# A change to a kernel

A Trainium2 kernel in Tile. Each change is traced through the code before it is run; then its result is given, and at the end why.

## The inputs

From the reference program:

~~~python
D_MODEL = 1024
BATCH = 1
SEQ = 1024
DEPTH = 2
CHUNK = 64
Q_BLOCK = 128
N_MIXERS = 2
N_A = (DEPTH + 1) // 2
N_B = DEPTH // 2
MLA_HEADS = 8
MLA_NOPE = 128
MLA_ROPE = 64
MLA_V = 128
MLA_Q_RANK = 384
MLA_KV_RANK = 256
MLA_IN = MLA_Q_RANK + MLA_KV_RANK + MLA_ROPE
ROPE_THETA = 10000.0
DIFF_HEADS = 8
DIFF_HEAD_DIM = 64
DIFF_V = 2 * DIFF_HEAD_DIM
DIFF_IN = 3 * DIFF_HEADS * 2 * DIFF_HEAD_DIM
D_FF = -(-8 * D_MODEL // (3 * 256)) * 256
ALPHA = (2 * DEPTH) ** 0.25
BETA = (8 * DEPTH) ** -0.25
LN_EPS = 1e-5
RMS_EPS = 1e-6
NEG_BIG = -1e30
kernel_name = "hybrid_mla_diffattn_deepnorm_encoder"
_drawn_inputs = setup_inputs
def setup_inputs(seed: int = 0) -> dict:
    key = jax.random.key(seed)
    ks = jax.random.split(key, 24)
    n = jax.random.normal
    f = jnp.float32
    d = D_MODEL
    return {
        "x": n(ks[0], (BATCH, SEQ, d), f),
        "mla_w_in": n(ks[1], (N_A, d, MLA_IN), f) * d ** -0.5,
        "mla_g_q": 1.0 + 0.02 * n(ks[2], (N_A, MLA_Q_RANK), f),
        "mla_g_kv": 1.0 + 0.02 * n(ks[3], (N_A, MLA_KV_RANK), f),
        "mla_w_uq": n(ks[4], (N_A, MLA_Q_RANK, MLA_HEADS * (MLA_NOPE + MLA_ROPE)), f) * MLA_Q_RANK ** -0.5,
        "mla_w_ukv": n(ks[5], (N_A, MLA_KV_RANK, MLA_HEADS * (MLA_NOPE + MLA_V)), f) * MLA_KV_RANK ** -0.5,
        "mla_w_o": n(ks[6], (N_A, MLA_HEADS * MLA_V, d), f) * (MLA_HEADS * MLA_V) ** -0.5 * BETA,
        "diff_w_in": n(ks[7], (N_B, d, DIFF_IN), f) * d ** -0.5,
        "diff_lam_q1": 0.1 * n(ks[8], (N_B, DIFF_HEAD_DIM), f),
        "diff_lam_k1": 0.1 * n(ks[9], (N_B, DIFF_HEAD_DIM), f),
        "diff_lam_q2": 0.1 * n(ks[10], (N_B, DIFF_HEAD_DIM), f),
        "diff_lam_k2": 0.1 * n(ks[11], (N_B, DIFF_HEAD_DIM), f),
        "diff_g_sub": 1.0 + 0.02 * n(ks[12], (N_B, DIFF_V), f),
        "diff_w_o": n(ks[13], (N_B, DIFF_HEADS * DIFF_V, d), f) * (DIFF_HEADS * DIFF_V) ** -0.5 * BETA,
        "ln_mix_g": 1.0 + 0.02 * n(ks[14], (DEPTH, d), f),
        "ln_mix_b": 0.02 * n(ks[15], (DEPTH, d), f),
        "ffn_w_gu": n(ks[16], (DEPTH, d, 2 * D_FF), f) * d ** -0.5,
        "ffn_w_down": n(ks[17], (DEPTH, D_FF, d), f) * D_FF ** -0.5 * BETA,
        "ln_ffn_g": 1.0 + 0.02 * n(ks[18], (DEPTH, d), f),
        "ln_ffn_b": 0.02 * n(ks[19], (DEPTH, d), f),
    }
def setup_inputs(seed=0):
    import zlib
    import numpy as np
    out = dict(_drawn_inputs(seed))
    spreads = {}
    factors = {'mla_g_q': 8.0, 'mla_g_kv': 8.0, 'diff_lam_k1': 8.0, 'diff_lam_q2': 8.0, 'diff_g_sub': 8.0}
    for name, (base, spread) in spreads.items():
        noise = np.random.default_rng([zlib.crc32(name.encode()), seed]).standard_normal(out[name].shape)
        drawn = base * np.exp(spread * noise) if base else spread * noise
        out[name] = __import__('jax').numpy.asarray(drawn.astype(out[name].dtype))
    for name, factor in factors.items():
        out[name] = (out[name] * factor).astype(out[name].dtype)
    return out
~~~

## The kernel

This version passes the check below. Parts that the changes do not touch are left out, as marked.

~~~python
import math
from contextlib import ExitStack
import concourse.bass as bass
import concourse.tile as tile
from concourse import mybir
from concourse._compat import with_exitstack
F32 = mybir.dt.float32
F32R = mybir.dt.float32r
AF = mybir.ActivationFunctionType
ALU = mybir.AluOpType
PSUM = bass.MemoryType.PSUM
DRAM = bass.MemoryType.DRAM
P = 128
S = 1024
D = 1024
NTB = S // P
KD = D // P
H = 8
RQ = 384
RKV = 256
NQ = RQ // P
NKV = RKV // P
ROPE = 64
DFF = 2816
NFF = DFF // P
ALPHA = 4.0 ** 0.25
LN_EPS = 1e-5
RMS_EPS = 1e-6
MLA_SCALE = float(192.0 ** -0.5)
# ... lines 30 to 32 left out
def trunk(
# ... lines 34 to 53 left out
    w_dn,
# ... lines 55 to 59 left out
    c_krope,
    c_bias_a,
    c_bias_b,
    out,
):
# ... lines 65 to 71 stand in the diff
    dr = ctx.enter_context(tc.tile_pool(name="dr", bufs=1, space=DRAM))
    ident = cp.tile([P, P], F32, tag="ident", name="ident")
    nc.sync.dma_start(ident, c_ident)
    mhalf = cp.tile([P, 2], F32, tag="mhalf", name="mhalf")
    V.memset(mhalf, -0.5)
    eps_rms = cp.tile([P, 1], F32, tag="eps", name="eps_rms")
    V.memset(eps_rms, RMS_EPS)
    def f32(t):
        return t.bitcast(F32)
    def big_tile(name, dt=F32R):
        return big.tile([P, 1024], dt, tag="big", name=name)
# ... lines 83 to 91 stand in the diff
    def load_w(src, cols, name, hi=None, lo=None):
        raw = wp.tile([P, 1024], F32, tag="wr", bufs=2, name=f"r_{name}")
        nc.sync.dma_start(raw[:, :cols], src)
        if hi is None:
            hi = wp.tile([P, 1024], F32R, tag="wh", name=f"h_{name}")
            lo = wp.tile([P, 1024], F32R, tag="wl", name=f"l_{name}")
        split_into(hi[:, :cols], lo[:, :cols], raw[:, :cols])
        return hi, lo
    def mm3(ps_out, pairs):
        n = len(pairs)
        for i, (lh, ll, rh, rl) in enumerate(pairs):
            T.matmul(ps_out, lh, rh, start=(i == 0), stop=False)
            T.matmul(ps_out, lh, rl, start=False, stop=False)
            T.matmul(ps_out, ll, rh, start=False, stop=(i == n - 1))
    def tr(ps_out, in_):
        T.transpose(ps_out, in_, ident)
# ... lines 108 to 111 left out
    def rstd_of(ssq, n, eps, scale, name):
        ve = small(f"ve_{name}", n)
        V.tensor_scalar(ve, ssq, scale, eps, ALU.mult, ALU.add)
        rs = small(f"rs_{name}", n)
        G.tensor_tensor(rs, ve, mhalf[:, :n], ALU.pow)
        return rs
    def layer_norm(z, sums, y, g, b, name):
# ... lines 119 to 121 left out
        A.activation(y, z, AF.Square, bias=nmu, scale=1.0, accum_out=ssq)
        rs = rstd_of(ssq, 1, LN_EPS, 1.0 / D, name)
# ... lines 124 to 126 left out
    def to_xT(y, xT, tb, name):
        hf, c = tb // 4, (tb % 4) * P
        pt = ps_s(f"xTp_{name}")
        for k in range(KD):
            tr(pt[:, k * P:(k + 1) * P], y[:, k * P:(k + 1) * P])
        pv = pt.rearrange("p (k t) -> p k t", k=KD)
        hi = xT[0][hf][:, :, c:c + P]
        lo = xT[1][hf][:, :, c:c + P]
        A.copy(hi, pv)
        V.tensor_tensor(lo, pv, f32(hi), ALU.subtract)
# ... lines 137 to 139 left out
                pool.tile([P, KD, 512], F32R, tag="xT", name=f"xT{p}{hf}_{name}", bufs=4)
# ... lines 141 to 144 left out
    def softmax_block(lp, q_pass, s_bias, i, scale, name):
        n = (i + 1) * P
        nb = 1 if n <= 512 else 2
        w = n // nb
        s = ps_s(f"s_{name}")
        for b in range(nb):
            for j, (lh, rh) in enumerate(q_pass):
                T.matmul(
                    s[:, b * 512:b * 512 + w],
                    lh,
                    rh[:, b * w:(b + 1) * w],
                    start=(j == 0),
                    stop=(j == len(q_pass) - 1),
                )
        l = lp.tile([P, 1024], F32, tag="l", name=f"l_{name}")
        mx = small(f"mx_{name}")
        sv = s.rearrange("p (b c) -> p b c", b=2)[:, :nb, :w]
        lv = l[:, :n].rearrange("p (b c) -> p b c", b=nb)
        bv = s_bias[:, 896 - P * i:1024].rearrange("p (b c) -> p b c", b=nb)
        V.tensor_tensor_reduce(lv, sv, bv, -scale, BIGF, ALU.add, ALU.min, mx)
        sm = small(f"sm_{name}")
        A.activation(l[:, :n], l[:, :n], AF.Exp, bias=mx, scale=-1.0, accum_out=sm)
# ... lines 167 to 201 stand in the diff
            b = bcast_row(pool, lnb, D, f"mb{layer}", "b")
            wo = []
# ... lines 204 to 216 stand in the diff
                oh = pool.tile([P, H, P], F32R, tag="oh", name=f"oh_{nm}")
                ol = pool.tile([P, H, P], F32R, tag="ol", name=f"ol_{nm}")
                A.copy(oh, of)
                V.tensor_tensor(ol, of, f32(oh), ALU.subtract)
# ... lines 221 to 227 stand in the diff
                    )
# ... lines 229 to 241 stand in the diff
                acc.append(a)
            chunks = [[2 * c, 2 * c + 1] for c in range(9)] + [[18, 19, 20, 21]]
            for ci, ch in enumerate(chunks):
                hs = []
                for f in ch:
                    nm = f"{layer}_{f}"
                    w = [load_w(w_gu[layer, f, kh], 1024, f"gu{nm}_{kh}") for kh in range(2)]
# ... lines 249 to 263 stand in the diff
                        c = slice(hf * 512, hf * 512 + 512)
# ... lines 265 to 272 stand in the diff
                    tcs = slice(tb * P, tb * P + P)
# ... lines 274 to 280 stand in the diff
                        ])
                        if last:
                            V.scalar_tensor_tensor(
                                acc[tb][:, c], acc[tb][:, c], 1.0, m, ALU.mult, ALU.add,
                                accum_out=sums[:, nh:nh + 1],
                            )
                        elif first:
                            V.scalar_tensor_tensor(acc[tb][:, c], acc[tb][:, c], ALPHA, m, ALU.mult, ALU.add)
# ... lines 289 to 299 stand in the diff
    V.tensor_scalar(gs, gs, 1.0 - LAMBDA_INIT, None, ALU.mult)
    ones = cp.tile([P, P], F32R, tag="ones", name="ones")
    nlam = cp.tile([P, 1], F32, tag="nlam", name="nlam")
    with tc.tile_pool(name="lam", bufs=1) as pool:
        ones_f = pool.tile([P, P], F32, tag="ones_f", name="ones_f")
        V.memset(ones_f, 1.0 / P)
        A.copy(ones, ones_f)
        lv = [bcast_row(pool, t, 64, f"lv{i}", f"lv{i}") for i, t in enumerate((lam_q1, lam_k1, lam_q2, lam_k2))]
        dots = pool.tile([P, 2], F32, tag="dots", name="dots")
        for i in range(2):
            V.tensor_tensor(lv[2 * i], lv[2 * i], lv[2 * i + 1], ALU.mult)
            V.tensor_reduce(dots[:, i:i + 1], lv[2 * i], mybir.AxisListType.X, ALU.add)
        A.activation(dots, dots, AF.Exp)
        V.tensor_tensor(nlam, dots[:, 1:2], dots[:, 0:1], ALU.subtract)
# ... lines 314 to 324 stand in the diff
        kt = pool.tile([P, NTB, P], F32, tag="kt", name="kt", bufs=1)
        nc.sync.dma_start(kt, c_krope)
        win = []
        xts = {}
        def load_x(tb):
            xt = pool.tile([P, D], F32, tag="x", name=f"x_{tb}")
            nc.sync.dma_start(xt, x[tb * P:(tb + 1) * P, :])
            xts[tb] = xt
        load_x(0)
        for k in range(KD):
            hi = pool.tile([P, 704], F32R, tag=f"wih{k}", name=f"wih{k}", bufs=1)
# ... lines 336 to 345 stand in the diff
                tr(pt[:, k * P:(k + 1) * P], xt[:, k * P:(k + 1) * P])
            xh = pool.tile([P, D], F32R, tag="xh", name=f"xh{tb}")
# ... lines 348 to 359 stand in the diff
            A.activation(junk[:, :256], hk[:, :256], AF.Square, accum_out=ssq[:, 1:2])
            ve = small(f"cve{tb}", 2)
            V.tensor_scalar(ve[:, 0:1], ssq[:, 0:1], 1.0 / RQ, RMS_EPS, ALU.mult, ALU.add)
            V.tensor_scalar(ve[:, 1:2], ssq[:, 1:2], 1.0 / RKV, RMS_EPS, ALU.mult, ALU.add)
# ... lines 364 to 371 stand in the diff
            V.tensor_tensor(rb[:, 0:32], hk[:, 288:320], kt[:, tb, 64:96], ALU.mult)
# ... lines 373 to 478 stand in the diff
    xT = ffn(xT, 0, xs_dr[0], xs_dr[1], ln_ffn_g[0], ln_ffn_b[0], xpool, False)
# ... lines 480 to 578 stand in the diff
def kernel(**inputs):
    import numpy as np
    import concourse.bacc as bacc
    from concourse.bass_utils import run_bass_kernel_spmd
# ... lines 583 to 586 left out
    w_uq = a["mla_w_uq"][0].reshape(NQ, P, H, 192)
    w_ukv = a["mla_w_ukv"][0].reshape(NKV, P, H, 256)
    w_a1 = np.concatenate(
        [
            w_uq[..., :128].transpose(2, 1, 0, 3).reshape(H, P, NQ * P),
            w_ukv[..., :128].transpose(2, 1, 0, 3).reshape(H, P, NKV * P),
# ... lines 593 to 597 left out
    w_a2 = np.concatenate([rope, uv], axis=2)
    wd = a["diff_w_in"][0].reshape(KD, P, 3, H, 128)
    w_b_qk = cc(wd[:, :, :2].transpose(3, 2, 1, 0, 4)).reshape(H, 2, P, KD * P)
    w_b_v = (
        wd[:, :, 2].reshape(2, 4, P, H // 2, 256).transpose(3, 0, 2, 1, 4).reshape(H // 2, 2, P, 1024)
    )
    gu = a["ffn_w_gu"].reshape(2, 2, 4, P, 2, NFF, P)
# ... lines 605 to 607 left out
    cos, sin = np.cos(ang).astype(f), np.sin(ang).astype(f)
# ... lines 609 to 646 left out
    dram, args = {}, []
# ... lines 648 to 656 left out
~~~

## The check

Each version is built for the chip and then run in the instruction-level simulator with its race detector on. The run must end, and the outputs must be finite and agree with the reference within bounds. A version can fail by a data race, a semaphore race, a deadlock, NaN or inf, wrong values, a read of memory that it has not written, or a refusal by the build. The simulator fills memory that was never written with NaN and refuses most reads of bytes that still belong to an earlier tile. Tile gives a tile its slot at its first write; tiles of one tag take their slots in the order in which the code first writes them, while other ready work may be reordered; a deadlock over slots is found when the kernel is built.

## Change 1, to the kernel above

~~~diff
--- before.py
+++ after.py
@@ -65,7 +65,7 @@
     nc = tc.nc
     V, A, G, T = nc.vector, nc.scalar, nc.gpsimd, nc.tensor
     cp = ctx.enter_context(tc.tile_pool(name="cp", bufs=1))
-    wp = ctx.enter_context(tc.tile_pool(name="wp", bufs=4))
+    wp = ctx.enter_context(tc.tile_pool(name="wp", bufs=3))
     big = ctx.enter_context(tc.tile_pool(name="big", bufs=12))
     sp = ctx.enter_context(tc.tile_pool(name="sp", bufs=8))
     ps = ctx.enter_context(tc.tile_pool(name="ps", bufs=1, space=PSUM))
@@ -83,9 +83,11 @@
     def ps_s(name):
         return ps.tile([P, 1024], F32, tag="s", bufs=2, name=name)
     def ps_m(name):
-        return ps.tile([P, 512], F32, tag="m", bufs=4, name=name)
+        return ps.tile([P, 512], F32, tag="m", bufs=2, name=name)
+    def ps_t(name):
+        return ps.tile([P, 512], F32, tag="t", bufs=2, name=name)
     def small(name, n=1):
-        return sp.tile([P, 2], F32, tag="small", name=name, bufs=20)[:, :n]
+        return sp.tile([P, 2], F32, tag="small", name=name, bufs=22)[:, :n]
     def split_into(hi, lo, raw):
         A.copy(hi, raw)
         G.tensor_tensor(lo, raw, f32(hi), ALU.subtract)
@@ -167,35 +169,49 @@
         r = small(f"r_{name}")
         V.reciprocal(r, sm)
         return l, r
-    def pv_group(ptp, ls, g, v_of, name):
+    def transpose_block(ptp, pts, l, i, name):
+        qc = (i % 2) * P
+        for jq in range(i // 4 + 1):
+            nj = min(4, i + 1 - 4 * jq)
+            if i % 2 == 0:
+                hi = ptp.tile([P, 4, 256], F32R, tag="pth", name=f"pth_{name}_{jq}")
+                lo = ptp.tile([P, 4, 256], F32R, tag="ptl", name=f"ptl_{name}_{jq}")
+                pts[jq] = (hi, lo)
+            hi, lo = pts[jq]
+            pt = ps_t(f"pt_{name}_{jq}")
+            for jj in range(nj):
+                j = 4 * jq + jj
+                tr(pt[:, jj * P:(jj + 1) * P], l[:, j * P:(j + 1) * P])
+            src = pt[:, :nj * P].rearrange("p (j q) -> p j q", j=nj)
+            hv, lv = hi[:, :nj, qc:qc + P], lo[:, :nj, qc:qc + P]
+            A.copy(hv, src)
+            V.tensor_tensor(lv, src, f32(hv), ALU.subtract)
+    def pv_group(pts, g, v_of, name):
         po = ps_m(f"o_{name}")
-        for jp in range(g + 1):
-            diag = jp == g
-            pt = ps_m(f"pt_{name}_{jp}")
-            ln = 384 if diag else 512
-            for jj in range(2):
-                j = 2 * jp + jj
-                for qq in range(2):
-                    if diag and jj == 1 and qq == 0:
-                        continue
-                    c = jj * 256 + qq * P - (P if diag and jj == 1 else 0)
-                    tr(pt[:, c:c + P], ls[qq][:, j * P:(j + 1) * P])
-            hi = ptp.tile([P, 512], F32R, tag="pth", name=f"pth_{name}_{jp}")
-            lo = ptp.tile([P, 512], F32R, tag="ptl", name=f"ptl_{name}_{jp}")
-            A.copy(hi[:, :ln], pt[:, :ln])
-            V.tensor_tensor(lo[:, :ln], pt[:, :ln], f32(hi[:, :ln]), ALU.subtract)
-            for jj in range(2):
-                j = 2 * jp + jj
-                vh, vl = v_of(j)
-                if diag and jj == 1:
-                    oc, pc = slice(P, 256), slice(256, 384)
-                else:
-                    oc, pc = slice(0, 256), slice(jj * 256, jj * 256 + 256)
-                last = j == 2 * g + 1
-                T.matmul(po[:, oc], vh, hi[:, pc], start=(j == 0), stop=False, skip_group_check=True)
-                T.matmul(po[:, oc], vh, lo[:, pc], start=False, stop=False, skip_group_check=True)
-                T.matmul(po[:, oc], vl, hi[:, pc], start=False, stop=last, skip_group_check=True)
+        nj = 2 * g + 2
+        for j in range(nj):
+            hi, lo = pts[j // 4]
+            vh, vl = v_of(j)
+            c = slice(P, 256) if j == nj - 1 else slice(0, 256)
+            first, last = j == 0, j == nj - 1
+            for a, b, st, sp_ in ((vh, hi, first, False), (vh, lo, False, False), (vl, hi, False, last)):
+                T.matmul(po[:, c], a, b[:, j % 4, c], start=st, stop=sp_, skip_group_check=True)
         return po
+    def attention(score, turn, mix, fill, la):
+        blocks = [(h, i) for h in range(H) for i in range(NTB)]
+        for fn in fill.get(-1, ()):
+            fn()
+        for b in range(la):
+            score(*blocks[b])
+        for b, (h, i) in enumerate(blocks):
+            if b and i % 2 == 0:
+                mix(blocks[b - 1][0], blocks[b - 1][1] // 2)
+            if b + la < len(blocks):
+                score(*blocks[b + la])
+            turn(h, i)
+            for fn in fill.get(b, ()):
+                fn()
+        mix(H - 1, 3)
     def out_proj(xpool, w_o, o_dram, x_src, x_dst, lng, lnb, xT, layer):
         with tc.tile_pool(name=f"op{layer}", bufs=2) as pool:
             g = bcast_row(pool, lng, D, f"mg{layer}", "g")
@@ -204,13 +220,15 @@
             for h in range(H):
                 if h < 6:
                     hi, lo = big_tile(f"woh{layer}_{h}"), big_tile(f"wol{layer}_{h}")
-                    load_w(w_o[h], 1024, f"wo{layer}_{h}", hi, lo)
                 else:
-                    hi, lo = load_w(w_o[h], 1024, f"wo{layer}_{h}")
+                    hi = pool.tile([P, D], F32R, tag=f"wh{h}", name=f"woh{layer}_{h}", bufs=1)
+                    lo = pool.tile([P, D], F32R, tag=f"wl{h}", name=f"wol{layer}_{h}", bufs=1)
+                load_w(w_o[h], 1024, f"wo{layer}_{h}", hi, lo)
                 wo.append((hi, lo))
+            ys = []
             for tb in range(NTB):
                 nm = f"a{layer}_{tb}"
-                of = pool.tile([P, H, P], F32, tag="of", name=f"of_{nm}")
+                of = pool.tile([P, H, P], F32, tag="of", name=f"of_{nm}", bufs=1)
                 nc.sync.dma_start(of, o_dram[:, :, tb * P:(tb + 1) * P].rearrange("h p q -> p h q"))
                 z = pool.tile([P, D], F32, tag="z", name=f"z_{nm}")
                 nc.sync.dma_start(z, x_src[tb * P:(tb + 1) * P, :])
@@ -221,7 +239,7 @@
                 sums = small(f"sum_{nm}", 2)
                 for nh in range(2):
                     c = slice(nh * 512, nh * 512 + 512)
-                    m = ps_m(f"zp_{nm}_{nh}")
+                    m = (ps_m if nh == 0 else ps_t)(f"zp_{nm}_{nh}")
                     mm3(m, [(oh[:, h, :], ol[:, h, :], wo[h][0][:, c], wo[h][1][:, c]) for h in range(H)])
                     V.scalar_tensor_tensor(
                         z[:, c], z[:, c], ALPHA, m, ALU.mult, ALU.add, accum_out=sums[:, nh:nh + 1]
@@ -229,13 +247,16 @@
                 y = pool.tile([P, D], F32, tag="y", name=f"y_{nm}")
                 layer_norm(z, sums, y, g, b, nm)
                 nc.sync.dma_start(x_dst[tb * P:(tb + 1) * P, :], y)
-                to_xT(y, xT, tb, nm)
+                ys.append(y)
+                if tb:
+                    to_xT(ys[tb - 1], xT, tb - 1, f"a{layer}_{tb - 1}")
+            to_xT(ys[-1], xT, NTB - 1, f"a{layer}_{NTB - 1}")
     def ffn(xT, layer, x_src, x_dst, lng, lnb, xpool, last_layer):
         new = None
         with tc.tile_pool(name=f"ff{layer}", bufs=2) as pool:
             g = bcast_row(pool, lng, D, f"fg{layer}", "g")
             b = bcast_row(pool, lnb, D, f"fb{layer}", "b")
-            acc = []
+            acc, ys = [], []
             for tb in range(NTB):
                 a = pool.tile([P, D], F32, tag="acc", name=f"acc{layer}_{tb}", bufs=8)
                 nc.sync.dma_start(a, x_src[tb * P:(tb + 1) * P, :])
@@ -249,15 +270,15 @@
                     hh, hl = big_tile(f"hh{nm}"), big_tile(f"hl{nm}")
                     for hf in range(2):
                         s = ps_s(f"gu{nm}_{hf}")
-                        for gu in range(2):
-                            prs = []
-                            for k in range(KD):
+                        for k in range(KD):
+                            for gu in range(2):
                                 wc = slice((k % 4) * 256 + gu * P, (k % 4) * 256 + gu * P + P)
-                                prs.append((
-                                    w[k // 4][0][:, wc], w[k // 4][1][:, wc],
-                                    xT[0][hf][:, k, :], xT[1][hf][:, k, :],
-                                ))
-                            mm3(s[:, gu * 512:(gu + 1) * 512], prs)
+                                o = s[:, gu * 512:(gu + 1) * 512]
+                                wh, wl = w[k // 4][0][:, wc], w[k // 4][1][:, wc]
+                                xh, xl = xT[0][hf][:, k, :], xT[1][hf][:, k, :]
+                                T.matmul(o, wh, xh, start=(k == 0), stop=False)
+                                T.matmul(o, wh, xl, start=False, stop=False)
+                                T.matmul(o, wl, xh, start=False, stop=(k == KD - 1))
                         t = pool.tile([P, 512], F32, tag="sg", name=f"sg{nm}_{hf}", bufs=3)
                         A.activation(t, s[:, :512], AF.Silu)
                         V.tensor_tensor(t, t, s[:, 512:], ALU.mult)
@@ -265,8 +286,14 @@
                         A.copy(hh[:, c], t)
                         V.tensor_tensor(hl[:, c], t, f32(hh[:, c]), ALU.subtract)
                     hs.append((hh, hl))
-                wd = [load_w(w_dn[layer, f], 1024, f"wd{layer}_{f}") for f in ch]
                 first, last = ci == 0, ci == len(chunks) - 1
+                wd = []
+                for q, f in enumerate(ch):
+                    if last and q < 3:
+                        wd.append(load_w(w_dn[layer, f], 1024, f"wd{layer}_{f}"))
+                    else:
+                        t = big_tile(f"wdh{layer}_{f}"), big_tile(f"wdl{layer}_{f}")
+                        wd.append(load_w(w_dn[layer, f], 1024, f"wd{layer}_{f}", *t))
                 if last and not last_layer:
                     new = new_xT(xpool, f"f{layer}")
                 for tb in range(NTB):
@@ -274,7 +301,7 @@
                     sums = small(f"fs{layer}_{tb}", 2) if last else None
                     for nh in range(2):
                         c = slice(nh * 512, nh * 512 + 512)
-                        m = ps_m(f"dn{layer}_{ci}_{tb}_{nh}")
+                        m = (ps_m if nh == 0 else ps_t)(f"dn{layer}_{ci}_{tb}_{nh}")
                         mm3(m, [
                             (hs[q][0][:, tcs], hs[q][1][:, tcs], wd[q][0][:, c], wd[q][1][:, c])
                             for q in range(len(ch))
@@ -289,11 +316,14 @@
                         else:
                             V.tensor_tensor(acc[tb][:, c], acc[tb][:, c], m, ALU.add)
                     if last:
-                        y = pool.tile([P, D], F32, tag="y", name=f"fy{layer}_{tb}")
+                        y = pool.tile([P, D], F32, tag="y", name=f"fy{layer}_{tb}", bufs=3)
                         layer_norm(acc[tb], sums, y, g, b, f"f{layer}_{tb}")
                         nc.sync.dma_start(x_dst[tb * P:(tb + 1) * P, :], y)
-                        if not last_layer:
-                            to_xT(y, new, tb, f"f{layer}_{tb}")
+                        ys.append(y)
+                        if not last_layer and tb:
+                            to_xT(ys[tb - 1], new, tb - 1, f"f{layer}_{tb - 1}")
+            if not last_layer:
+                to_xT(ys[-1], new, NTB - 1, f"f{layer}_{NTB - 1}")
         return new
     gs = cp.tile([P, 1], F32, tag="gs", name="gs")
     nc.sync.dma_start(gs, g_sub)
@@ -314,11 +344,16 @@
         V.tensor_scalar(nlam, nlam, -LAMBDA_INIT, None, ALU.add)
     o_dr = [dr.tile([H, P, S], F32, name=f"o_dr{l}") for l in range(2)]
     xs_dr = [dr.tile([S, D], F32, name=f"xs_dr{l}") for l in range(3)]
-    cqh = [big_tile(f"cqh{k}") for k in range(NQ)]
-    cql = [big_tile(f"cql{k}") for k in range(NQ)]
-    ckh = [big_tile(f"ckh{k}") for k in range(NKV)]
-    ckl = [big_tile(f"ckl{k}") for k in range(NKV)]
+    cpair = [
+        [[big_tile(f"c{p}{k}{hf}").rearrange("p (k t) -> p k t", k=2) for hf in range(2)] for k in range(2)]
+        for p in range(2)
+    ]
+    clast = [big_tile(f"cl{p}") for p in range(2)]
     kr1, kr2 = big_tile("kr1"), big_tile("kr2")
+    def lat(p, k, t0, n):
+        if k < 4:
+            return cpair[p][k // 2][t0 // 512][:, k % 2, t0 % 512:t0 % 512 + n]
+        return clast[p][:, t0:t0 + n]
     with tc.tile_pool(name="a0", bufs=2) as pool:
         gq = bcast_row(pool, g_q, RQ, "gq", "gq")
         gk = bcast_row(pool, g_kv, RKV, "gk", "gk")
@@ -336,10 +371,8 @@
             lo = pool.tile([P, 704], F32R, tag=f"wil{k}", name=f"wil{k}", bufs=1)
             load_w(w_in_a[k], 704, f"win{k}", hi, lo)
             win.append((hi, lo))
-        for tb in range(NTB):
-            tcs = slice(tb * P, tb * P + P)
-            if tb:
-                load_x(tb)
+        xs = {}
+        def turn_x(tb):
             xt = xts[tb]
             pt = ps_s(f"xp{tb}")
             for k in range(KD):
@@ -348,12 +381,16 @@
             xl = pool.tile([P, D], F32R, tag="xl", name=f"xl{tb}")
             A.copy(xh, pt)
             V.tensor_tensor(xl, pt, f32(xh), ALU.subtract)
-            hq, hk = ps_m(f"hq{tb}"), ps_m(f"hk{tb}")
-            for o, c in ((hq[:, :384], slice(0, 384)), (hk[:, :320], slice(384, 704))):
-                mm3(o, [
-                    (xh[:, k * P:(k + 1) * P], xl[:, k * P:(k + 1) * P], win[k][0][:, c], win[k][1][:, c])
-                    for k in range(KD)
-                ])
+            xs[tb] = (xh, xl)
+        def latents(tb):
+            xh, xl = xs[tb]
+            hq, hk = ps_m(f"hq{tb}"), ps_t(f"hk{tb}")
+            for k in range(KD):
+                kc = slice(k * P, (k + 1) * P)
+                wh, wl = win[k]
+                for lh, w, st, sp_ in ((xh, wh, k == 0, False), (xh, wl, False, False), (xl, wh, False, k == KD - 1)):
+                    T.matmul(hq[:, :384], lh[:, kc], w[:, 0:384], start=st, stop=sp_)
+                    T.matmul(hk[:, :320], lh[:, kc], w[:, 384:704], start=st, stop=sp_)
             junk = pool.tile([P, 384], F32, tag="junk", name=f"junk{tb}")
             ssq = small(f"ssq{tb}", 2)
             A.activation(junk, hq[:, :384], AF.Square, accum_out=ssq[:, 0:1])
@@ -364,8 +401,6 @@
             rs = small(f"crs{tb}", 2)
             G.tensor_tensor(rs, ve, mhalf, ALU.pow)
             cn = pool.tile([P, 768], F32, tag="cn", name=f"cn{tb}")
-            V.scalar_tensor_tensor(cn[:, :384], hq[:, :384], rs[:, 0:1], gq, ALU.mult, ALU.mult)
-            V.scalar_tensor_tensor(cn[:, 384:640], hk[:, :256], rs[:, 1:2], gk, ALU.mult, ALU.mult)
             ra = pool.tile([P, 64], F32, tag="ra", name=f"ra{tb}")
             rb = pool.tile([P, 64], F32, tag="rb", name=f"rb{tb}")
             V.tensor_tensor(ra, hk[:, 256:320], kt[:, tb, 0:64], ALU.mult)
@@ -373,106 +408,151 @@
             V.tensor_tensor(rb[:, 32:64], hk[:, 256:288], kt[:, tb, 96:128], ALU.mult)
             V.tensor_tensor(cn[:, 640:704], ra, rb, ALU.add)
             V.tensor_tensor(cn[:, 704:768], ra, rb, ALU.add)
+            V.scalar_tensor_tensor(cn[:, :384], hq[:, :384], rs[:, 0:1], gq, ALU.mult, ALU.mult)
+            V.scalar_tensor_tensor(cn[:, 384:640], hk[:, :256], rs[:, 1:2], gk, ALU.mult, ALU.mult)
+            return cn
+        def turn_c(tb, cn):
+            hf, c, tcs = tb // 4, slice((tb % 4) * P, (tb % 4) * P + P), slice(tb * P, tb * P + P)
             pc = ps_s(f"cp{tb}")
             for k in range(6):
                 tr(pc[:, k * P:(k + 1) * P], cn[:, k * P:(k + 1) * P])
-            dst = [(cqh[k], cql[k]) for k in range(NQ)] + [(ckh[k], ckl[k]) for k in range(NKV)] + [(kr1, kr2)]
-            for k, (hi, lo) in enumerate(dst):
-                A.copy(hi[:, tcs], pc[:, k * P:(k + 1) * P])
-                V.tensor_tensor(lo[:, tcs], pc[:, k * P:(k + 1) * P], f32(hi[:, tcs]), ALU.subtract)
+            for k in range(2):
+                src = pc[:, k * 256:(k + 1) * 256].rearrange("p (k t) -> p k t", k=2)
+                hi, lo = cpair[0][k][hf][:, :, c], cpair[1][k][hf][:, :, c]
+                A.copy(hi, src)
+                V.tensor_tensor(lo, src, f32(hi), ALU.subtract)
+            for src, hi, lo in (
+                (pc[:, 512:640], clast[0][:, tcs], clast[1][:, tcs]),
+                (pc[:, 640:768], kr1[:, tcs], kr2[:, tcs]),
+            ):
+                A.copy(hi, src)
+                V.tensor_tensor(lo, src, f32(hi), ALU.subtract)
+        for tb in range(NTB):
+            if tb:
+                load_x(tb)
+        turn_x(0)
+        prev = None
+        for tb in range(NTB):
+            if tb + 1 < NTB:
+                turn_x(tb + 1)
+            if prev is not None:
+                turn_c(tb - 1, prev)
+            prev = latents(tb)
+        turn_c(NTB - 1, prev)
     with ExitStack() as st:
         pool = st.enter_context(tc.tile_pool(name="a1", bufs=2))
         lp = st.enter_context(tc.tile_pool(name="a1l", bufs=4))
-        ptp = st.enter_context(tc.tile_pool(name="a1p", bufs=5))
+        ptp = st.enter_context(tc.tile_pool(name="a1p", bufs=3))
         cos = pool.tile([P, S], F32, tag="cos", name="cos", bufs=1)
         nc.sync.dma_start(cos, c_cos)
         sin = pool.tile([P, S], F32, tag="sin", name="sin", bufs=1)
         nc.sync.dma_start(sin, c_sin)
         ba = pool.tile([P, S], F32, tag="ba", name="ba", bufs=1)
         nc.sync.dma_start(ba, c_bias_a)
-        vt, qr = {}, {}
-        def proj_pair(pr):
-            wh, wl = load_w(w_a2[pr], 896, f"wa2_{pr}")
-            for hf in range(2):
-                hs = slice(hf * 512, hf * 512 + 512)
-                m = ps_m(f"qr{pr}_{hf}")
-                mm3(m, [(wh[:, k * P:k * P + P], wl[:, k * P:k * P + P], cqh[k][:, hs], cql[k][:, hs])
-                        for k in range(NQ)])
-                ra = pool.tile([P, 512], F32, tag="qra", name=f"qra{pr}_{hf}", bufs=1)
-                rb = pool.tile([P, 512], F32, tag="qrb", name=f"qrb{pr}_{hf}", bufs=1)
-                V.tensor_tensor(ra, m, cos[:, hs], ALU.mult)
-                for a, b in ((0, 32), (32, 0), (64, 96), (96, 64)):
-                    V.tensor_tensor(rb[a:a + 32, :], m[b:b + 32, :], sin[b:b + 32, hs], ALU.mult)
-                G.tensor_tensor(ra, ra, rb, ALU.add)
-                q0 = pool.tile([P, 512], F32R, tag="qr0", name=f"qr0_{pr}_{hf}", bufs=3)
-                q1 = pool.tile([P, 512], F32R, tag="qr1", name=f"qr1_{pr}_{hf}", bufs=3)
-                A.copy(q0[0:64, :], ra[0:64, :])
-                V.tensor_tensor(q0[64:128, :], ra[0:64, :], f32(q0[0:64, :]), ALU.subtract)
-                A.copy(q1[64:128, :], ra[64:128, :])
-                V.tensor_tensor(q1[0:64, :], ra[64:128, :], f32(q1[64:128, :]), ALU.subtract)
-                qr[2 * pr, hf] = q0
-                qr[2 * pr + 1, hf] = q1
-            for tb in range(NTB):
-                tcs = slice(tb * P, tb * P + P)
-                m = ps_m(f"v{pr}_{tb}")
-                mm3(m[:, :256], [
-                    (ckh[k][:, tcs], ckl[k][:, tcs],
-                     wh[:, 384 + k * 256:640 + k * 256], wl[:, 384 + k * 256:640 + k * 256])
-                    for k in range(NKV)
-                ])
-                vh = pool.tile([P, 256], F32R, tag="vh", name=f"vh{pr}_{tb}", bufs=12)
-                vl = pool.tile([P, 256], F32R, tag="vl", name=f"vl{pr}_{tb}", bufs=12)
-                A.copy(vh, m[:, :256])
-                V.tensor_tensor(vl, m[:, :256], f32(vh), ALU.subtract)
-                vt[pr, tb] = (vh, vl)
-        def proj_head(h):
-            wh, wl = load_w(w_a1[h], 640, f"wa1_{h}")
-            kh = pool.tile([P, S], F32R, tag="kh", name=f"kh{h}")
-            kl = pool.tile([P, S], F32R, tag="kl", name=f"kl{h}")
-            qn = []
-            for hf in range(2):
-                hs = slice(hf * 512, hf * 512 + 512)
-                m = ps_m(f"qn{h}_{hf}")
-                mm3(m, [(wh[:, k * P:k * P + P], wl[:, k * P:k * P + P], cqh[k][:, hs], cql[k][:, hs])
-                        for k in range(NQ)])
-                qh = pool.tile([P, 512], F32R, tag="qh", name=f"qh{h}_{hf}", bufs=3)
-                ql = pool.tile([P, 512], F32R, tag="ql", name=f"ql{h}_{hf}", bufs=3)
-                A.copy(qh, m)
-                V.tensor_tensor(ql, m, f32(qh), ALU.subtract)
-                qn.append((qh, ql))
-                m = ps_m(f"kn{h}_{hf}")
-                mm3(m, [(wh[:, (3 + k) * P:(4 + k) * P], wl[:, (3 + k) * P:(4 + k) * P], ckh[k][:, hs], ckl[k][:, hs])
-                        for k in range(NKV)])
-                A.copy(kh[:, hs], m)
-                V.tensor_tensor(kl[:, hs], m, f32(kh[:, hs]), ALU.subtract)
-            return qn, kh, kl
-        def attn_a(h, prj):
-            qn, kh, kl = prj
-            for g in range(4):
-                ls = []
-                for i in (2 * g, 2 * g + 1):
-                    hf, c = i // 4, slice((i % 4) * P, (i % 4) * P + P)
-                    qh, ql = qn[hf][0][:, c], qn[hf][1][:, c]
-                    qq = qr[h, hf][:, c]
-                    l, r = softmax_block(
-                        lp, [(qh, kh), (qh, kl), (ql, kh), (qq, kr1), (qq, kr2)], ba, i, MLA_SCALE, f"a{h}_{i}"
-                    )
-                    n = (i + 1) * P
-                    G.tensor_scalar(l[:, :n], l[:, :n], r, 1.0, ALU.mult, ALU.mult)
-                    ls.append(l)
-                hc = slice((h % 2) * P, (h % 2) * P + P)
-                po = pv_group(ptp, ls, g, lambda j: (vt[h // 2, j][0][:, hc], vt[h // 2, j][1][:, hc]), f"a{h}_{g}")
-                ob = pool.tile([P, 256], F32, tag="ob", name=f"ob{h}_{g}")
-                A.copy(ob, po[:, :256])
-                nc.sync.dma_start(o_dr[0][h, :, g * 256:(g + 1) * 256], ob)
-        proj_pair(0)
-        prj = proj_head(0)
-        for h in range(H):
-            attn_a(h, prj)
-            if h + 1 < H:
-                if h % 2 == 1:
-                    proj_pair((h + 1) // 2)
-                prj = proj_head(h + 1)
+        vt, qr, qn, kn, wts, lt, pts = {}, {}, {}, {}, {}, {}, {}
+        def q_rope(pr, hf):
+            if hf == 0:
+                wts["p", pr] = load_w(w_a2[pr], 896, f"wa2_{pr}")
+            wh, wl = wts["p", pr]
+            t0 = hf * 512
+            hs = slice(t0, t0 + 512)
+            m = ps_m(f"qr{pr}_{hf}")
+            mm3(m, [(wh[:, k * P:k * P + P], wl[:, k * P:k * P + P], lat(0, k, t0, 512), lat(1, k, t0, 512))
+                    for k in range(NQ)])
+            ra = pool.tile([P, 512], F32, tag="qra", name=f"qra{pr}_{hf}", bufs=1)
+            rb = pool.tile([P, 512], F32, tag="qrb", name=f"qrb{pr}_{hf}", bufs=1)
+            V.tensor_tensor(ra, m, cos[:, hs], ALU.mult)
+            for a, b in ((0, 32), (32, 0), (64, 96), (96, 64)):
+                V.tensor_tensor(rb[a:a + 32, :], m[b:b + 32, :], sin[b:b + 32, hs], ALU.mult)
+            G.tensor_tensor(ra, ra, rb, ALU.add)
+            q0 = pool.tile([P, 512], F32R, tag="qr0", name=f"qr0_{pr}_{hf}", bufs=3)
+            q1 = pool.tile([P, 512], F32R, tag="qr1", name=f"qr1_{pr}_{hf}", bufs=3)
+            A.copy(q0[0:64, :], ra[0:64, :])
+            V.tensor_tensor(q0[64:128, :], ra[0:64, :], f32(q0[0:64, :]), ALU.subtract)
+            A.copy(q1[64:128, :], ra[64:128, :])
+            V.tensor_tensor(q1[0:64, :], ra[64:128, :], f32(q1[64:128, :]), ALU.subtract)
+            qr[2 * pr, hf] = q0
+            qr[2 * pr + 1, hf] = q1
+        def values(pr, tb):
+            wh, wl = wts["p", pr]
+            m = ps_m(f"v{pr}_{tb}")
+            mm3(m[:, :256], [
+                (lat(0, NQ + k, tb * P, P), lat(1, NQ + k, tb * P, P),
+                 wh[:, 384 + k * 256:640 + k * 256], wl[:, 384 + k * 256:640 + k * 256])
+                for k in range(NKV)
+            ])
+            vh = pool.tile([P, 256], F32R, tag="vh", name=f"vh{pr}_{tb}", bufs=12)
+            vl = pool.tile([P, 256], F32R, tag="vl", name=f"vl{pr}_{tb}", bufs=12)
+            A.copy(vh, m[:, :256])
+            V.tensor_tensor(vl, m[:, :256], f32(vh), ALU.subtract)
+            vt[pr, tb] = (vh, vl)
+        def q_nope(h, hf):
+            if hf == 0:
+                wts["h", h] = load_w(w_a1[h], 640, f"wa1_{h}")
+            wh, wl = wts["h", h]
+            t0 = hf * 512
+            m = ps_m(f"qn{h}_{hf}")
+            mm3(m, [(wh[:, k * P:k * P + P], wl[:, k * P:k * P + P], lat(0, k, t0, 512), lat(1, k, t0, 512))
+                    for k in range(NQ)])
+            qh = pool.tile([P, 512], F32R, tag="qh", name=f"qh{h}_{hf}", bufs=3)
+            ql = pool.tile([P, 512], F32R, tag="ql", name=f"ql{h}_{hf}", bufs=3)
+            A.copy(qh, m)
+            V.tensor_tensor(ql, m, f32(qh), ALU.subtract)
+            qn[h, hf] = (qh, ql)
+        def k_nope(h, hf):
+            wh, wl = wts["h", h]
+            if hf == 0:
+                kn[h] = tuple(pool.tile([P, S], F32R, tag=f"kn{p}", name=f"kn{p}_{h}") for p in range(2))
+            kh, kl = kn[h]
+            t0 = hf * 512
+            hs = slice(t0, t0 + 512)
+            m = ps_m(f"kn{h}_{hf}")
+            mm3(m, [(wh[:, (3 + k) * P:(4 + k) * P], wl[:, (3 + k) * P:(4 + k) * P],
+                     lat(0, NQ + k, t0, 512), lat(1, NQ + k, t0, 512)) for k in range(NKV)])
+            A.copy(kh[:, hs], m)
+            V.tensor_tensor(kl[:, hs], m, f32(kh[:, hs]), ALU.subtract)
+        def score_a(h, i):
+            hf, c = i // 4, slice((i % 4) * P, (i % 4) * P + P)
+            (qh, ql), (kh, kl), qq = qn[h, hf], kn[h], qr[h, hf]
+            l, r = softmax_block(
+                lp,
+                [(qh[:, c], kh), (qh[:, c], kl), (ql[:, c], kh), (qq[:, c], kr1), (qq[:, c], kr2)],
+                ba, i, MLA_SCALE, f"a{h}_{i}",
+            )
+            n = (i + 1) * P
+            V.tensor_scalar(l[:, :n], l[:, :n], r, None, ALU.mult)
+            lt[h, i] = l
+        def turn_a(h, i):
+            transpose_block(ptp, pts.setdefault((h, i // 2), {}), lt.pop((h, i)), i, f"a{h}_{i}")
+        def mix_a(h, g):
+            hc = slice((h % 2) * P, (h % 2) * P + P)
+            po = pv_group(pts.pop((h, g)), g, lambda j: tuple(v[:, hc] for v in vt[h // 2, j]), f"a{h}_{g}")
+            ob = pool.tile([P, 256], F32, tag="ob", name=f"ob{h}_{g}")
+            A.copy(ob, po[:, :256])
+            nc.sync.dma_start(o_dr[0][h, :, g * 256:(g + 1) * 256], ob)
+        fill = {}
+        def at(slot, fn, *args):
+            fill.setdefault(slot, []).append(lambda: fn(*args))
+        for fn, args in ((q_rope, (0, 0)), (q_nope, (0, 0)), (k_nope, (0, 0))):
+            at(-1, fn, *args)
+        for slot, tbs in ((0, (0, 1)), (2, (2, 3)), (3, (4, 5)), (4, (6, 7))):
+            for tb in tbs:
+                at(slot, values, 0, tb)
+        at(0, q_rope, 0, 1)
+        at(0, q_nope, 0, 1)
+        at(1, k_nope, 0, 1)
+        for h in range(1, H):
+            b = 8 * (h - 1)
+            if h % 2 == 0:
+                at(b + 0, q_rope, h // 2, 0)
+                for slot, tb in ((3, 0), (4, 1), (6, 2), (7, 3), (8, 4), (9, 5), (10, 6), (11, 7)):
+                    at(b + slot, values, h // 2, tb)
+                at(b + 5, q_rope, h // 2, 1)
+            at(b + 1, q_nope, h, 0)
+            at(b + 3, k_nope, h, 0)
+            at(b + 6, q_nope, h, 1)
+            at(b + 7, k_nope, h, 1)
+        attention(score_a, turn_a, mix_a, fill, 2)
     xpool = ctx.enter_context(tc.tile_pool(name="xp", bufs=4))
     xT = new_xT(xpool, "m0")
     out_proj(xpool, w_o_a, o_dr[0], x, xs_dr[0], ln_mix_g[0], ln_mix_b[0], xT, 0)
@@ -480,99 +560,111 @@
     with ExitStack() as st:
         pool = st.enter_context(tc.tile_pool(name="b1", bufs=2))
         lp = st.enter_context(tc.tile_pool(name="b1l", bufs=4))
-        ptp = st.enter_context(tc.tile_pool(name="b1p", bufs=4))
+        ptp = st.enter_context(tc.tile_pool(name="b1p", bufs=3))
         bb = pool.tile([P, S], F32, tag="bb", name="bb", bufs=1)
         nc.sync.dma_start(bb, c_bias_b)
-        vt = {}
-        def proj_v(pr):
-            w = [load_w(w_b_v[pr, kh], 1024, f"wbv{pr}_{kh}") for kh in range(2)]
-            for tb in range(NTB):
-                hf, c = tb // 4, slice((tb % 4) * P, (tb % 4) * P + P)
-                m = ps_m(f"bv{pr}_{tb}")
-                mm3(m[:, :256], [
-                    (xT[0][hf][:, k, c], xT[1][hf][:, k, c],
-                     w[k // 4][0][:, (k % 4) * 256:(k % 4) * 256 + 256],
-                     w[k // 4][1][:, (k % 4) * 256:(k % 4) * 256 + 256])
-                    for k in range(KD)
-                ])
-                vh = pool.tile([P, 256], F32R, tag="vh", name=f"bvh{pr}_{tb}", bufs=8)
-                vl = pool.tile([P, 256], F32R, tag="vl", name=f"bvl{pr}_{tb}", bufs=8)
-                A.copy(vh, m[:, :256])
-                V.tensor_tensor(vl, m[:, :256], f32(vh), ALU.subtract)
-                vt[pr, tb] = (vh, vl)
-        def proj_qk(h):
-            qs = [big_tile(f"bq{h}_{m}") for m in range(2)]
-            k1 = [big_tile(f"bk1{h}_{m}") for m in range(2)]
-            k2 = [big_tile(f"bk2{h}_{m}") for m in range(2)]
+        vt, qk, wts, lt, pts, obs = {}, {}, {}, {}, {}, {}
+        def values_b(pr, tb):
+            if tb == 0:
+                wts["v", pr] = [load_w(w_b_v[pr, kh], 1024, f"wbv{pr}_{kh}") for kh in range(2)]
+            w = wts["v", pr]
+            hf, c = tb // 4, slice((tb % 4) * P, (tb % 4) * P + P)
+            m = ps_m(f"bv{pr}_{tb}")
+            mm3(m[:, :256], [
+                (xT[0][hf][:, k, c], xT[1][hf][:, k, c],
+                 w[k // 4][0][:, (k % 4) * 256:(k % 4) * 256 + 256],
+                 w[k // 4][1][:, (k % 4) * 256:(k % 4) * 256 + 256])
+                for k in range(KD)
+            ])
+            vh = pool.tile([P, 256], F32R, tag="vh", name=f"bvh{pr}_{tb}", bufs=8)
+            vl = pool.tile([P, 256], F32R, tag="vl", name=f"bvl{pr}_{tb}", bufs=8)
+            A.copy(vh, m[:, :256])
+            V.tensor_tensor(vl, m[:, :256], f32(vh), ALU.subtract)
+            vt[pr, tb] = (vh, vl)
+        def proj_b(h, which, hf):
+            if hf == 0:
+                wts[which, h] = load_w(w_b_qk[h, which], 1024, f"wb{h}_{which}")
+                nm = ("bq",) if which == 0 else ("bk1", "bk2")
+                qk[which, h] = [[big_tile(f"{n}{h}_{mp}") for mp in range(2)] for n in nm]
+            wh, wl = wts[which, h]
+            hs = slice(hf * 512, hf * 512 + 512)
+            m = ps_m(f"bp{h}_{which}_{hf}")
+            mm3(m, [(wh[:, k * P:k * P + P], wl[:, k * P:k * P + P], xT[0][hf][:, k, :], xT[1][hf][:, k, :])
+                    for k in range(KD)])
             sc = float(2.0 ** (h + 1) / 8.0)
-            for qk in range(2):
-                wh, wl = load_w(w_b_qk[h, qk], 1024, f"wb{h}_{qk}")
-                for hf in range(2):
-                    hs = slice(hf * 512, hf * 512 + 512)
-                    m = ps_m(f"bp{h}_{qk}_{hf}")
-                    mm3(m, [(wh[:, k * P:k * P + P], wl[:, k * P:k * P + P], xT[0][hf][:, k, :], xT[1][hf][:, k, :])
-                            for k in range(KD)])
-                    for mp in range(2):
-                        a = slice(mp * 64, mp * 64 + 64)
-                        b = slice(64 - mp * 64, 128 - mp * 64)
-                        if qk == 0:
-                            A.activation(qs[mp][a, hs], m[a, :], AF.Copy, scale=sc)
-                            V.scalar_tensor_tensor(
-                                qs[mp][b, hs], m[a, :], sc, f32(qs[mp][a, hs]), ALU.mult, ALU.subtract
-                            )
-                        else:
-                            A.copy(k1[mp][a, hs], m[a, :])
-                            A.copy(k1[mp][b, hs], m[a, :])
-                            V.tensor_tensor(k2[mp][a, hs], m[a, :], f32(k1[mp][a, hs]), ALU.subtract)
-                            V.tensor_tensor(k2[mp][b, hs], m[a, :], f32(k1[mp][a, hs]), ALU.subtract)
-            return qs, k1, k2
-        def attn_b(h, prj):
-            qs, k1, k2 = prj
-            lsc = float(2.0 ** -(h + 1))
-            ob = None
-            for g in range(4):
-                ls = []
-                for i in (2 * g, 2 * g + 1):
-                    c = slice(i * P, i * P + P)
-                    n = (i + 1) * P
-                    pr = [
-                        softmax_block(lp, [(qs[m][:, c], k1[m]), (qs[m][:, c], k2[m])], bb, i, lsc, f"b{h}_{i}_{m}")
-                        for m in range(2)
-                    ]
-                    (l0, r0), (l1, r1) = pr
-                    rn = small(f"rn{h}_{i}")
-                    V.tensor_scalar(rn, r1, nlam, None, ALU.mult)
-                    G.tensor_scalar(l1[:, :n], l1[:, :n], rn, 1.0, ALU.mult, ALU.mult)
-                    V.scalar_tensor_tensor(l0[:, :n], l0[:, :n], r0, l1[:, :n], ALU.mult, ALU.add)
-                    ls.append(l0)
-                hc = slice((h % 2) * P, (h % 2) * P + P)
-                po = pv_group(ptp, ls, g, lambda j: (vt[h // 2, j][0][:, hc], vt[h // 2, j][1][:, hc]), f"b{h}_{g}")
-                if g % 2 == 0:
-                    ob = pool.tile([P, 512], F32, tag="ob", name=f"bob{h}_{g}", bufs=1)
-                oc = slice((g % 2) * 256, (g % 2) * 256 + 256)
-                V.tensor_copy(ob[:, oc], po[:, :256])
-                if g % 2 == 1:
-                    sq = ps_m(f"sq{h}_{g}")
-                    A.activation(sq, ob, AF.Square)
-                    sh = ptp.tile([P, 512], F32R, tag="pth", name=f"sqh{h}_{g}")
-                    sl = ptp.tile([P, 512], F32R, tag="ptl", name=f"sql{h}_{g}")
-                    A.copy(sh, sq)
-                    V.tensor_tensor(sl, sq, f32(sh), ALU.subtract)
-                    m = ps_m(f"ms{h}_{g}")
-                    T.matmul(m, ones, sh, start=True, stop=False)
-                    T.matmul(m, ones, sl, start=False, stop=True)
-                    A.activation(m, m, AF.Ln, bias=eps_rms, scale=1.0)
-                    A.activation(m, m, AF.Exp, scale=-0.5)
-                    V.scalar_tensor_tensor(ob, ob, gs, m, ALU.mult, ALU.mult)
-                    nc.sync.dma_start(o_dr[1][h, :, (g // 2) * 512:(g // 2) * 512 + 512], ob)
-        proj_v(0)
-        prj = proj_qk(0)
-        for h in range(H):
-            attn_b(h, prj)
-            if h + 1 < H:
-                if h % 2 == 1:
-                    proj_v((h + 1) // 2)
-                prj = proj_qk(h + 1)
+            for mp in range(2):
+                a = slice(mp * 64, mp * 64 + 64)
+                b = slice(64 - mp * 64, 128 - mp * 64)
+                if which == 0:
+                    q = qk[0, h][0][mp]
+                    A.activation(q[a, hs], m[a, :], AF.Copy, scale=sc)
+                    V.scalar_tensor_tensor(q[b, hs], m[a, :], sc, f32(q[a, hs]), ALU.mult, ALU.subtract)
+                else:
+                    k1, k2 = qk[1, h][0][mp], qk[1, h][1][mp]
+                    A.copy(k1[a, hs], m[a, :])
+                    V.tensor_tensor(k2[a, hs], m[a, :], f32(k1[a, hs]), ALU.subtract)
+                    A.copy(k1[b, hs], m[a, :])
+                    V.tensor_tensor(k2[b, hs], m[a, :], f32(k1[a, hs]), ALU.subtract)
+        def score_b(h, i):
+            c = slice(i * P, i * P + P)
+            n = (i + 1) * P
+            (l0, r0), (l1, r1) = [
+                softmax_block(
+                    lp,
+                    [(qk[0, h][0][m][:, c], qk[1, h][0][m]), (qk[0, h][0][m][:, c], qk[1, h][1][m])],
+                    bb, i, float(2.0 ** -(h + 1)), f"b{h}_{i}_{m}",
+                )
+                for m in range(2)
+            ]
+            rn = small(f"rn{h}_{i}")
+            V.tensor_scalar(rn, r1, nlam, None, ALU.mult)
+            G.tensor_scalar(l1[:, :n], l1[:, :n], rn, 1.0, ALU.mult, ALU.mult)
+            V.scalar_tensor_tensor(l0[:, :n], l0[:, :n], r0, l1[:, :n], ALU.mult, ALU.add)
+            lt[h, i] = l0
+        def turn_b(h, i):
+            transpose_block(ptp, pts.setdefault((h, i // 2), {}), lt.pop((h, i)), i, f"b{h}_{i}")
+        def mix_b(h, g):
+            hc = slice((h % 2) * P, (h % 2) * P + P)
+            po = pv_group(pts.pop((h, g)), g, lambda j: tuple(v[:, hc] for v in vt[h // 2, j]), f"b{h}_{g}")
+            if g % 2 == 0:
+                obs[h] = pool.tile([P, 512], F32, tag="ob", name=f"bob{h}_{g}", bufs=1)
+            ob = obs[h]
+            V.tensor_copy(ob[:, (g % 2) * 256:(g % 2) * 256 + 256], po[:, :256])
+            if g % 2 == 1:
+                sq = ps_t(f"sq{h}_{g}")
+                A.activation(sq, ob, AF.Square)
+                sh = ptp.tile([P, 512], F32R, tag="pth", name=f"sqh{h}_{g}")
+                sl = ptp.tile([P, 512], F32R, tag="ptl", name=f"sql{h}_{g}")
+                A.copy(sh, sq)
+                V.tensor_tensor(sl, sq, f32(sh), ALU.subtract)
+                m = ps_m(f"ms{h}_{g}")
+                T.matmul(m, ones, sh, start=True, stop=False)
+                T.matmul(m, ones, sl, start=False, stop=True)
+                A.activation(m, m, AF.Ln, bias=eps_rms, scale=1.0)
+                A.activation(m, m, AF.Exp, scale=-0.5)
+                V.scalar_tensor_tensor(ob, ob, gs, m, ALU.mult, ALU.mult)
+                nc.sync.dma_start(o_dr[1][h, :, (g // 2) * 512:(g // 2) * 512 + 512], ob)
+        fill = {}
+        def at(slot, fn, *args):
+            fill.setdefault(slot, []).append(lambda: fn(*args))
+        at(-1, proj_b, 0, 0, 0)
+        at(-1, proj_b, 0, 1, 0)
+        for tb in range(4):
+            at(-1, values_b, 0, tb)
+        at(0, proj_b, 0, 0, 1)
+        at(0, proj_b, 0, 1, 1)
+        for tb in range(4, 8):
+            at(tb - 3, values_b, 0, tb)
+        for h in range(1, H):
+            b = 8 * (h - 1)
+            at(b + 1, proj_b, h, 0, 0)
+            at(b + 3, proj_b, h, 0, 1)
+            at(b + 5, proj_b, h, 1, 0)
+            at(b + 7, proj_b, h, 1, 1)
+            if h % 2 == 0:
+                for slot, tb in ((8, 0), (8, 1), (9, 2), (10, 3), (11, 4), (12, 5), (13, 6), (14, 7)):
+                    at(b + slot, values_b, h // 2, tb)
+        attention(score_b, turn_b, mix_b, fill, 1)
     xT = new_xT(xpool, "m1")
     out_proj(xpool, w_o_b, o_dr[1], xs_dr[1], xs_dr[2], ln_mix_g[1], ln_mix_b[1], xT, 1)
     ffn(xT, 1, xs_dr[2], out, ln_ffn_g[1], ln_ffn_b[1], xpool, True)
~~~

### Trace

1. The diff, in order.
 - `wp` goes from 4 to 3 buffers, so tags `wh` and `wl` have 3 slots each; `wr` keeps 2.
 - PSUM: `m` drops to 2, new tag `t` has 2, `s` keeps 2 double-bank tiles. `small` goes 20 to 22.
 - `transpose_block`, `pv_group`, `attention`: `pth`/`ptl` become [P,4,256], with a deferred mix and `fill` slots.
 - `out_proj`: own tags `wh6..wl7`, `of` at 1, deferred `to_xT`.
 - `ffn`: gate and up interleaved over k, `wd` mostly in `big`, `y` at 3.
 - a0: `cpair`/`clast`/`lat`, all `load_x` calls first, staged `turn_x`/`latents`/`turn_c`.
 - a1 and b1: projections become fill pieces with weights held in `wts`.

2. PSUM. `s` takes 2×2 banks, `m` 2 and `t` 2, which is 8 banks. In `ffn` gate and up write columns 0:512 and 512:1024, separate banks, so `start=(k == 0)` of one does not clear the other. The Trainium skill's PSUM page gives the zero region as one 2 KiB bank, so this closes; `hq` and `hk` are separate tiles and close likewise.

3. `pv_group`. Are unwritten columns of `hi` read? Take g=0: block i=0 writes j=0, columns 0:128; i=1 writes j=0 and 1, columns 128:256. The reads are j=0 with 0:256, and j=1 with `slice(P, 256)`. For g=3, i=6 writes j 0..6 and i=7 writes 0..7; only j=7 is narrowed. All reads hit written bytes. Accumulation starts at j=0 over 0:256, so j=nj-1 adds to its right half.

4. `pth` slots. At most 2 pairs are live for g≥2, and `mix` comes before the next even `turn`. In `mix_b`, `sqh` is a third. Three slots hold.

5. Latents. `lat(p,k)` covers k=0..3 by `cpair`, k=4 by `clast`; `turn_c` writes 0:256, 256:512, then 512:640 and 640:768 to `kr1`/`kr2`. Tile count is 8+2+2=12 of the 12 `big` slots. Each half has its own view, and `t0 % 512 + n` never exceeds 512.

6. `load_x(1..7)` precedes `turn_x(0)`, while `x` has 2 slots. Does `x_2` block for ever? It waits for the transposes of `x_0`, which need only `x_0`, `ident` and a PSUM tile. Nothing they need comes after `x_2`, and other ready work may pass it. Closed.

7. a1 fills. A score for block x is issued at iteration x-2, so needs fills up to x-3. Head h, i=0: x=8h=b+8 needs b+5; the pieces sit at b+0, b+1, b+3. For i=4 the bound is b+9; pieces sit at b+5, b+6, b+7. Head 0, i=4: bound 1; pieces at 0, 0, 1. Values: mix(0,3) at 8 needs tb 7, filled at 4; for even h, tb 7 at b+11 precedes b+16.

8. a1 weights in `wh`. `wts["p",0]`, `wts["h",0]` and `wts["h",1]` make three; the last is loaded in slot 1 after `k_nope(0,1)`. `wts["p",1]` comes at 8, when p0 (last use 4) and h1 (last use 7) are done. Three slots hold.

9. Space in b1, in KiB: `bb` 4, `vh` 8, `vl` 8, `ob` 2, `l` 16, `pth`+`ptl` 24, `big` 48, `wp` 8+12+12, `xp` 64, total 206 = 210944 bytes. With `cp` at 1152 and `small` at 22×32=704 this is 212800, against about 208 KiB. It fits on the printed lines; the b1 pools and `wp` sum as before, with +64 from `small`. `out_proj`: 60+48+32+64=204 KiB plus 1856 bytes also fits, taking `g` and `b` at one buffer (their helper is left out).

10. `ffn` slots. Non-last chunk: `hs` 4 and `wd` 4 of 12 `big`. Last chunk: `hs` 8, `wd` 2 in `big`, 3 in `wh`/`wl`, after the gate weights' last readers. Closed. `y` holds two live tiles of 3.

11. b1 fills by time. A score is issued at x-1, so needs x-2: head h, i=0 needs b+6, pieces at b+1 and b+5; i=4 needs b+10, pieces at b+3 and b+7. Values for h even start at b+8, after mix(h-1,3) frees `vh`. Values order closes.

12. b1 weights, head 0. The -1 list runs `proj_b(0,0,0)`, `proj_b(0,1,0)`, then `values_b(0,0..3)`.
 - `proj_b(0,0,0)`: `wts[which, h] = load_w(w_b_qk[h, which], 1024, ...)` takes `wh` slot 1.
 - `proj_b(0,1,0)` takes slot 2.
 - `values_b(0,0)`: `[load_w(w_b_v[pr, kh], 1024, f"wbv{pr}_{kh}") for kh in range(2)]` takes slot 3 for `wbv0_0`, and `wbv0_1` needs a fourth.
 Can one of the first three be released? Slot 1 is read again by `at(0, proj_b, 0, 0, 1)`, slot 2 by `at(0, proj_b, 0, 1, 1)`, slot 3 by every `values_b(0, tb)` up to tb=7 in fill 4. So none is free at that point in the code.

13. Could the scheduler run `proj_b(0,0,1)` first, as in step 6? Its product goes to `m = ps_m("bp0_0_1")`. Tag `m` has 2 slots, first written in code order: `bv0_0`, `bv0_1`, `bv0_2`, `bv0_3` precede it. `bv0_0` accumulates over k=0..7, and k=4..7 read `w[1]`, which is `wbv0_1`. It therefore cannot finish or be evacuated. `bv0_1` may take the other slot, with the same need. `bv0_2` then has no slot, so `bp0_0_1` never gets one.
 The cycle: `wbv0_1` waits for slot 1 (or 2) of `wh`; that release waits for `bp0_0_1` (or `bp0_1_1`); those wait for `m`; `m` waits for `bv0_0`; `bv0_0` waits for `wbv0_1`. The tag `wl` has the same count. With 4 buffers the four weights would have fitted; this hunk set makes it 3.

14. Later heads. For h≥2, the two `v` weights from b+8 meet one `q` weight at b+9..b+11, then one `k` weight at b+13: three at most. Only the preamble exceeds the count.

15. Weighing. Space is tight but fits, and the other pieces order correctly. The preamble of the second attention needs four live `wh` tiles in three slots, and the tag order of `m` shuts the only way round. That holds on every schedule, so the forecast is a slot deadlock, found when the kernel is built.

Verdict before the run: it deadlocks (chance of passing: 4 in 100).

### Result

The version deadlocked.

~~~text
DeadlockException: Deadlock detected!
Tile h_wbv0_1_9589 (needed by I-9591, InstTensorCopy from kernel.py::92) is waiting for a slot of tag 'wh' of pool 'wp' (bufs=3); all of that tag's slots are held by h_wb0_0_9503, h_wb0_1_9540, h_wbv0_0_9583.
Tile r_wb1_1_10222 (needed by I-10223, InstDMACopy from kernel.py::96) is waiting for a slot of tag 'wr' of pool 'wp' (bufs=2); all of that tag's slots are held by r_wb1_0_9883, r_wbv0_1_9587.
Tile bv0_2_9651 (needed by I-9652, InstMatmult from kernel.py::105) is waiting for a slot of tag 'm' of pool 'ps' (bufs=2); all of that tag's slots are held by bv0_0_9593, bv0_1_9622.
If the tiles on a line above must be live at the same time, raise bufs= for their tag or give some of them another tag.
  line 745, in kernel: with tile.TileContext(nc) as tc:
~~~

## Trying a fix

Steps 12 and 13 found this: `wbv0_1` is the fourth live tile of tag `wh` at 3 buffers, behind `wb0_0`, `wb0_1` and `wbv0_0`; tag `m` is held by `bv0_0` and `bv0_1`. One head-0 weight must end its reads before the value weights load.

~~~diff
--- before.py
+++ after.py
@@ -649,8 +649,8 @@
             fill.setdefault(slot, []).append(lambda: fn(*args))
         at(-1, proj_b, 0, 0, 0)
+        at(-1, proj_b, 0, 0, 1)
         at(-1, proj_b, 0, 1, 0)
         for tb in range(4):
             at(-1, values_b, 0, tb)
-        at(0, proj_b, 0, 0, 1)
         at(0, proj_b, 0, 1, 1)
         for tb in range(4, 8):
~~~

Both query halves now precede `wb0_1`, so `wb0_0` is released before `wbv0_1` needs its slot; the key weight and two value weights make three. Fill 1 adds `wb1_0` after fill 0 ends `wb0_1`, again three, and from slot 16 on the count stays at three. No tile or byte is added. The remaining risk is a fault in the second attention or later that the deadlock hid, or the narrow space total of step 9. Chance of passing: 85 in 100.

The patched version passed the check.

The run confirms that drawing `proj_b(0, 0, 1)` forward clears the deadlock and that nothing it hid fails this check; the patched version was not run on a chip. It cures the fault, and the price is that this piece stands in the preamble and no longer in the fill after block 0. Drawing `proj_b(0, 1, 1)` forward instead would free a slot likewise, untested. "from slot 16 on the count stays at three": three is the maximum; slot 16 has two.

## Why change 1 failed

The deciding rule is that tiles of one tag take their slots at first write in code order; it comes from the stated check. A weight kept in `wts` for a later piece holds its slot until that piece, and a piece queued behind waiting work on another tag cannot run early. Before the change `bufs=4` and the undivided `proj_v` and `proj_qk`, each using up its weights before the next loads, protected these lines.

On a chip. The build stops while the instructions are being ordered, so no program exists and nothing reaches a chip.

The trace in hindsight. Steps 12 and 13 decided it, and the run of the patched version bears them out.

Step 9 rested on left-out lines for `g` and `b`; the patched version was built to the end and passed, so the space suffices.

To carry over. When a change cuts a pool's `bufs`, or splits work so that a loaded tile is read again in a later piece, count the tiles of that tag live at each point of the issue list, the preamble included, and check whether their last readers must queue for another tag held by the waiting work.
